# A change to a kernel

A Trainium2 kernel in raw Bass. Each change is traced through the code before it is run; then its result is given, and at the end why.

## The inputs

From the reference program:

~~~python
D_MODEL = 1024
BATCH = 1
SEQ = 512
DEPTH = 1
HEAD_DIM = 64
ATTN_HEADS = 8
ATTN_KV_HEADS = 2
ATTN_GROUP = ATTN_HEADS // ATTN_KV_HEADS
RET_HEADS = 8
ATTN_WIDTH = ATTN_HEADS * HEAD_DIM
KV_WIDTH = ATTN_KV_HEADS * HEAD_DIM
RET_WIDTH = RET_HEADS * HEAD_DIM
MIX_WIDTH = ATTN_WIDTH + RET_WIDTH
IN_PROJ = ATTN_WIDTH + 2 * KV_WIDTH + 4 * RET_WIDTH
WINDOW = 128
BLOCK = 128
RET_CHUNK = 128
ROPE_THETA = 10000.0
D_FF = -(-8 * D_MODEL // (3 * 256)) * 256
EPS = 1e-6
NEG_INF = -1e30
D_FF_2 = 2816
MLSTM_HEADS = 4
MLSTM_DQK = 128
MLSTM_DV = 256
MLSTM_CHUNK = 64
CONV_WIDTH = 4
FOX_HEADS = 16
FOX_DH = 64
FOX_BLOCK = 128
N_MOD = 9
MLSTM_QK = MLSTM_HEADS * MLSTM_DQK
MLSTM_V = MLSTM_HEADS * MLSTM_DV
FOX_W = FOX_HEADS * FOX_DH
MIX_SPLITS = (MLSTM_QK, MLSTM_QK, MLSTM_V, MLSTM_V, MLSTM_HEADS, MLSTM_HEADS, FOX_W, FOX_W, FOX_W, FOX_HEADS, D_MODEL, D_MODEL)
MIX_WIDTH_2 = 2 * MLSTM_QK + 2 * MLSTM_V + 2 * MLSTM_HEADS + 3 * FOX_W + FOX_HEADS + 2 * D_MODEL
def setup_inputs(seed=0):
    out = dict(first_inputs(seed))
    for name, value in second_inputs(seed + 1).items():
        if name != "x":
            out[name + "_2"] = value
    return out
def setup_inputs(seed=0):
    import zlib
    import numpy as np
    out = dict(_drawn_inputs(seed))
    spreads = {}
    factors = {'attn_norm_w': 2.814,
     'q_norm_w': 8.0,
     'k_norm_w': 8.0,
     'attn_sink': 8.0,
     'ret_norm_w': 6.735,
     'ffn_norm_w': 4.19,
     'b_ada_2': 4.579,
     'ffn1_norm_g_2': 8.0,
     'mix_norm_g_2': 8.0,
     'conv_b_2': 64.0,
     'mlstm_norm_g_2': 64.0,
     'fox_q_norm_g_2': 8.0,
     'fox_k_norm_g_2': 8.0,
     'ffn2_norm_g_2': 8.0,
     'conv_w_2': 8.0}
    for name, (base, spread) in spreads.items():
        noise = np.random.default_rng([zlib.crc32(name.encode()), seed]).standard_normal(out[name].shape)
        drawn = base * np.exp(spread * noise) if base else spread * noise
        out[name] = __import__('jax').numpy.asarray(drawn.astype(out[name].dtype))
    for name, factor in factors.items():
        out[name] = (out[name] * factor).astype(out[name].dtype)
    return out
~~~

## The kernel

This version passes the check below. Parts that the changes do not touch are left out, as marked.

~~~python
from contextlib import ExitStack
import numpy as np
import concourse.bass as bass
from concourse import mybir
F32 = mybir.dt.float32
F32R = mybir.dt.float32r
BF16 = mybir.dt.bfloat16
ALU = mybir.AluOpType
ACT = mybir.ActivationFunctionType
AX = mybir.AxisListType
P = 128
S = 512
D = 1024
KC = D // P
NB = S // P
DH = 64
# ... lines 17 to 25 left out
MH = 4
DQK = 128
DV = 256
FH = 16
CONV = 4
# ... lines 31 to 34 left out
N_MLSTM, N_FOX, N_MERGE = 6 * MH, 24, 32
SLAB = {}
TILE = {}
_n = _q = 0
for _name, _count in (("att", N_ATT), ("ret", N_RET), ("out", N_OUT), ("ff0", N_FF), ("down0", N_DOWN),
                      ("ff1", N_FF), ("down1", N_DOWN), ("mlstm", N_MLSTM), ("fox", N_FOX),
                      ("merge", N_MERGE), ("out2", N_OUT), ("ff2", N_FF), ("down2", N_DOWN)):
    SLAB[_name], TILE[_name] = _n, _q
# ... lines 43 to 45 left out
_c = 0
for _name, _count in (("attn_norm", KC), ("ffn_norm", KC), ("ffn1_norm", KC), ("mix_norm", KC), ("ffn2_norm", KC),
                      ("q_norm", 1), ("k_norm", 1), ("ret_norm", RH // 2), ("sink", AH), ("decay_f", RH),
                      ("decay_b", RH), ("b_ada", NMOD * KC), ("b_gates", 1), ("b_mlstm", 6 * MH),
                      ("conv_w", 2 * MH * CONV), ("conv_b", 2 * MH), ("mlstm_norm", 2 * MH), ("b_fox", 24),
                      ("fox_q", FH // 2), ("fox_k", FH // 2), ("b_merge", 16), ("sel", MH), ("selp", FH // 2)):
# ... lines 52 to 59 stand in the diff
    with ctx:
        def sb(name, shape, dt=F32, scope=ctx):
            return scope.enter_context(nc.sbuf_tensor(name, shape, dt))
        sems = {}
        def sem(name):
            if name not in sems:
                sems[name] = ctx.enter_context(nc.semaphore(name))
            return sems[name]
        def primed(count):
            return count + 1
# ... lines 70 to 79 left out
        ident = sb("ident", [P, P])
        ones = sb("ones", [P, P])
# ... lines 82 to 86 left out
        ssum = sb("ssum", [P, S])
# ... lines 88 to 140 left out
        sel = sb("sel", [96, MH, P], BF16, mix)
        selp = sb("selp", [P, 2, P], F32R, mix)
        fsp = sb("fsp", [P, S], F32R, mix)
        mls = ExitStack()
        ghi = sb("ghi", [P, KC * 96], F32R, mls)
        glo = sb("glo", [P, KC * 96], F32R, mls)
        zg = sb("zg", [96, S], F32, mls)
        zt = sb("zt", [96, S], F32, mls)
# ... lines 149 to 177 stand in the diff
        fsq = sb("fsq", [P, 2, S], F32, fox)
        frs = sb("frs", [P, 2, S], F32, fox)
        fq = sb("fq", [P, 2, S], F32, fox)
        fk = sb("fk", [P, 2, S], F32, fox)
        fvraw = sb("fvraw", [P, S], F32, fox)
# ... lines 183 to 193 left out
        mg = sb("mg", [P, 1, S], F32, mix)
        mix.close()
        bank = [ctx.enter_context(nc.psum_tensor(f"bank{i}", [P, S], F32)) for i in range(8)]
        proj = bank[0:2]
        def c1(name, i=0, rows=slice(0, P)):
            if isinstance(i, int):
                return col[rows, COL[name] + i:COL[name] + i + 1]
            return col[rows, bass.ds(i + COL[name], 1)]
# ... lines 202 to 267 left out
                sp.wait_ge(sem("ada_acc"), primed(i * 4 + (r0 + max(s - 1, 0))))
# ... lines 269 to 328 left out
        def _(pe):
            def slab(n, s, b, uses, ih, il, chunks, first=True, last=True, ready=None, part=None):
# ... lines 331 to 335 left out
                for j in range(lo, hi):
# ... lines 337 to 339 left out
                    W = slice(j * P, j * P + P)
                    for a, (w, v) in enumerate(((whi, ih), (whi, il), (wlo, ih))):
                        mm = nc.tensor.matmul(proj[b][:], w[:, s, W], v[:, k, :], start=first and j == 0 and a == 0,
# ... lines 343 to 349 left out
                pe.wait_ge(sem("ssum"), primed((KC - 1) * (r + 1)))
# ... lines 351 to 354 left out
                                 skip_group_check=True).then_inc(sem("norm_sum"), 1)
# ... lines 356 to 391 left out
            pe.wait_ge(sem("ones"), 1)
            def sums_and_turn(p):
                pe.wait_ge(sem("rope_raw"), p + 1)
                pe.wait_ge(sem("rope_out"), primed(p))
                nc.tensor.matmul(bank[5][:], blk[:], rsq[:], start=True, stop=True).then_inc(sem("rope_ss"), 1)
                nc.tensor.matmul(bank[6][:], rot[:], rraw[:, p % 2, :], start=True, stop=True).then_inc(sem("rope_rot"), 1)
            def win_scores(t, b):
                lo, hi = keys(b)
                W = window(2 * b)
# ... lines 401 to 403 left out
                    pe.wait_ge(sem("rope_out"), primed(2))
                else:
                    pe.wait_ge(sem("ret_decayed"), t * 2)
                C = slice(lo * P, (hi + 1) * P)
                for e in range(2):
                    H = slice(e * DH, e * DH + DH)
                    nc.tensor.matmul(bank[2 + e][:, 0:W], qall[H, t, b * P:(b + 1) * P], kf[H, C], start=True, stop=False, skip_group_check=True)
                for e in range(2):
                    dst = bank[2 + e]
# ... lines 413 to 416 left out
                    nc.tensor.matmul(dst[:, W:W + 1], ident[:], c1("sink", t + e * (AH // 2)), start=True, stop=True,
                                     skip_group_check=True).then_inc(sem("scores"), 1)
            def win_turn(t, k):
                pe.wait_ge(sem("probs_scaled"), primed(t * 8 + (k + 1)))
# ... lines 421 to 423 left out
                    pe.wait_ge(sem("rope_out"), primed(t * 2 + QT))
                for j in range(window(k) // P):
                    tr = nc.tensor.transpose(bank[5 + k % 2][:, j * P:(j + 1) * P], prob[:, k % 2, j * P:(j + 1) * P], ident[:])
                tr.then_inc(sem("pT_ready"), 1)
            def win_values(t, b):
# ... lines 429 to 435 left out
                for j in range(hi - lo + 1):
                    for e in range(2):
                        H = slice(e * DH, e * DH + DH)
                        mm = nc.tensor.matmul(bank[7][H, b * P:(b + 1) * P], vtok[:, lo + j, H], pT[:, e, j * P:(j + 1) * P],
# ... lines 440 to 444 left out
                    pe.wait_ge(sem("rope_out"), primed(t * 2 + QT))
# ... lines 446 to 448 left out
            def ret_keys_turn(t):
                pe.wait_ge(sem("rope_out"), primed(t * 2 + (QT + 2)))
                for b in range(NB):
                    tr = nc.tensor.transpose(bank[5][:, b * P:(b + 1) * P], rkf[:, b * P:(b + 1) * P], ident[:])
                tr.then_inc(sem("ret_kT"), 1)
            def ret_scores():
                for b in range(NB):
                    for e in range(2):
                        H, B = slice(e * DH, e * DH + DH), slice(b * P, (b + 1) * P)
                        mm = nc.tensor.matmul(bank[2 + e][:, B], rkf[H, B], rqf[H, B], start=True, stop=True, skip_group_check=True)
                        if b == NB - 1:
                            mm.then_inc(sem("ret_scores"), 1)
            def ret_states(t):
# ... lines 462 to 464 left out
                for e in range(2):
                    for b in range(NB):
                        mm = nc.tensor.matmul(kv[:, e, :, b], kz[:, b, e, :], rvtok[:, b, e * DH:e * DH + DH], start=True, stop=True,
                                              skip_group_check=True)
                mm.then_inc(sem("ret_kv"), 1)
            def ret_inner(t):
                pe.wait_ge(sem("ret_decayed"), t * 2 + 2)
                for b in range(NB):
                    for e in range(2):
                        H, B = slice(e * DH, e * DH + DH), slice(b * P, (b + 1) * P)
                        nc.tensor.matmul(bank[4][H, B], rvtok[:, b, H], prob[:, e, B], start=b == 0, stop=False, skip_group_check=True)
            def ret_cross(t):
# ... lines 477 to 479 left out
                for c in range(NB):
                    for e in range(2):
                        H, C = slice(e * DH, e * DH + DH), slice(c * P, (c + 1) * P)
                        at = 1 + e * NB * DH + c
                        mm = nc.tensor.matmul(bank[4][H, C], rst[:, at:at + NB * (DH - 1) + 1:NB], qx[:, e, C], start=False,
# ... lines 485 to 513 left out
                pe.wait_ge(sem("evac0"), primed(t * 2 + (TILE["ret"] // 2 + 2)))
# ... lines 515 to 537 left out
            pe.wait_ge(sem("evac1"), primed(N_ATT // 2))
# ... lines 539 to 549 left out
            def ff_slab(run, i, s):
                n = SLAB[f"ff{run}"] + s
                uses = (TILE[f"ff{run}"] + s) // 2 - (1 if s < 4 else 0)
                slab(i * 4 + n, s % 2, s % 2, i * 2 + uses, xh, xl, range(KC), ready=("x_lo", KC * (NORM[run] - 1)) if s == 2 else None)
            def ff_tiles(run):
# ... lines 555 to 558 left out
                with pe.Fori(0, FC // 2 - 1) as i:
# ... lines 560 to 566 left out
            pe.wait_ge(sem("gates_split"), 2)
            unscaled(3, lambda k: ghi[:, k * 96:(k + 1) * 96], lambda k: glo[:, k * 96:(k + 1) * 96], bank[4][0:96, :], 2, 1, "gates",
                     rows=96)
            def mlstm_scores(hd, b):
                pe.wait_ge(sem("m_weighted"), primed(hd * NB + max(b - 1, 0)))
                nc.tensor.matmul(bank[2 + b % 2][:, 0:S - b * P], qk[:, 1, b * P:(b + 1) * P], qk[:, 0, b * P:S],
# ... lines 573 to 620 stand in the diff
                pe.wait_ge(sem("probs"), t * 8 + (UA + 2 * b))
                if b == 0:
                    pe.wait_ge(sem("f_qk"), primed(t * 2 + 2))
                    pe.wait_ge(sem("f_sel"), t + 1)
                for e in range(2):
                    H = slice(e * DH, e * DH + DH)
                    nc.tensor.matmul(bank[2 + e][:, 0:W], fq[H, tt, b * P:W], fk[H, tt, 0:W], start=True, stop=False,
                                     skip_group_check=True)
                for e in range(2):
                    H = slice(e * DH, e * DH + DH)
                    nc.tensor.matmul(bank[2 + e][:, 0:W], selp[H, tt, :], fsp[H, 0:W], start=False, stop=False,
                                     skip_group_check=True)
                for e in range(2):
                    nc.tensor.matmul(bank[2 + e][:, W - P:W], identb[:], leb[:], start=False, stop=True,
                                     skip_group_check=True).then_inc(sem("scores"), 1)
            def fox_turn(t, k):
                b = k // 2
                pe.wait_ge(sem("probs_scaled"), primed(t * 8 + (UA + k + 1)))
                pe.wait_ge(sem("pT_copied"), t * 8 + (UA + k - 1))
                for j in range(b + 1):
                    tr = nc.tensor.transpose(bank[5 + k % 2][:, j * P:(j + 1) * P], fprob[:, k % 2, j * P:(j + 1) * P], ident[:])
                tr.then_inc(sem("pT_ready"), 1)
            def fox_values(t, b):
# ... lines 644 to 647 left out
                for j in range(b + 1):
                    for e in range(2):
                        H = slice(e * DH, e * DH + DH)
                        mm = nc.tensor.matmul(bank[7][H, b * P:(b + 1) * P], fv[:, j, H], fpT[:, e, j * P:(j + 1) * P],
# ... lines 652 to 658 left out
            def fox_turn_values(t, i, s):
                pe.wait_ge(sem(f"evac{s % 2}"), primed(i * 3 + (TILE["fox"] + s) // 2 + 1))
                transpose_values(fvraw, bank[4], "f_vT")
            def fox_pair(i, tt, more=True):
                t = i * 2 + tt
                s = 3 * tt + 3
                for b in range(NB):
# ... lines 666 to 671 left out
                    for part in BESIDE[b]:
                        if isinstance(part, tuple):
                            j, lo, hi = part
                            if more:
                                wide("fox", i, 6, s + j, part=(lo, hi))
                            else:
                                ih, il = (yah, yal) if j == 1 else (xh, xl)
                                wide("merge", 0, 4, j, ih=ih, il=il, ready=("m_y", 0) if j == 1 else None, part=(lo, hi))
                        elif more and part < 2:
                            fox_sums(t + 1, i, s + part, part)
# ... lines 682 to 693 stand in the diff
                for tt in range(2):
                    fox_pair(i, tt)
            fox_pair(FH // 4 - 1, 0)
            fox_pair(FH // 4 - 1, 1, more=False)
            wide("merge", 0, 4, 3, ih=ybh, il=ybl, ready=("yb_lo", 0))
            with pe.Fori(0, KC - 1) as m:
# ... lines 700 to 703 left out
            with pe.Fori(0, N_OUT // 2) as i:
                for s in range(2):
                    wide("out2", i, 2, s, ih=mgh, il=mgl, ready=("mg_lo", 0))
# ... lines 707 to 709 left out
        def _(act):
            def split(i, per, n0, k, width):
# ... lines 712 to 715 left out
                nc.scalar.activation(whi[:, s, 0:width], raw[:, s, 0:width], ACT.Copy).then_inc(sem("w_hi"), 1)
# ... lines 717 to 734 left out
                    act.wait_ge(sem("ssum"), primed(m + ((KC - 1) * r - 1)))
                nc.scalar.activation(sqn[:, k, :], chunk(h, m), ACT.Square).then_inc(sem("sq"), 1)
            def inverse_root(name, i, src, dst, width):
                nc.scalar.activation(dst, src, ACT.Ln, scale=1.0 / width, bias=epsc[:]).then_inc(sem(name + "_ln"), 1)
                act.wait_ge(sem(name + "_ln"), i + 1)
                nc.scalar.activation(dst, dst, ACT.Exp, scale=-0.5).then_inc(sem(name + "_rstd"), 1)
# ... lines 741 to 743 left out
                act.wait_ge(sem("norm_sum"), primed(r + 1))
# ... lines 745 to 757 left out
            act.wait_ge(sem("ones"), 1)
# ... lines 759 to 769 left out
            act.wait_ge(sem("norm_sum"), primed(1))
            inverse_root("norm", 0, bank[6][:], rstd[:], D)
            def rope_tile(p):
                act.wait_ge(sem(f"evac{p % 2}"), primed(p // 2 + 1))
                act.wait_ge(sem("rope_out"), primed(max(p - 1, 0)))
                nc.scalar.activation(rsq[:], pT[:, p % 2, :], ACT.Square)
                nc.scalar.activation(rraw[:, p % 2, :], pT[:, p % 2, :], ACT.Identity,
                                     scale=c1("q_norm" if p else "k_norm")).then_inc(sem("rope_raw"), 1)
# ... lines 778 to 781 left out
                    act.wait_ge(sem("rope_out"), primed(p))
                inverse_root("rope", p, bank[5][:], rr[:], DH)
            def win_exps(t, k):
# ... lines 785 to 789 left out
                W = window(k) + 1
                nc.scalar.activation(prob[:, e, 0:W], bank[2 + e][:, 0:W], ACT.Exp, bias=st[:, 1:2],
                                     accum_out=st[:, 2:3]).then_inc(sem("probs"), 1)
# ... lines 793 to 801 left out
            def ret_query_decays(t):
                for d in range(2):
                    at = (t * 2 + d) * P
                    nc.scalar.activation(xi[:, at:at + P], rel[:, (2 + d) * P:(3 + d) * P], ACT.Exp,
                                         scale=lgp[:, d * 4 + t:d * 4 + t + 1]).then_inc(sem("ret_consts"), 1)
            def ret_key_decays():
                for d in range(2):
                    H = slice(d * DH, d * DH + DH)
                    nc.scalar.activation(zeta[:, d * RH:(d + 1) * RH], lg[:, d * RH:(d + 1) * RH], ACT.Exp,
                                         scale=rel[:, 4 * P + d:4 * P + d + 1]).then_inc(sem("ret_consts"), 1)
# ... lines 812 to 839 left out
                act.wait_ge(sem("evac1"), primed(t * 2 + (TILE["ret"] // 2 + 2)))
# ... lines 841 to 888 left out
                        nc.scalar.activation(gsil[:, jj, :], proj[0][:], ACT.Silu).then_inc(sem("evac0"), 1)
# ... lines 890 to 892 left out
                        act.wait_ge(sem("evac1"), primed(i * 2 + (TILE[f"ff{run}"] // 2 + 2 * i0 + jj + 1)))
                        nc.scalar.activation(chunk(acth, j), aprod[:, jj, :], ACT.Copy).then_inc(sem("act_hi"), 1)
                return step
            def ff_first(run):
                n = SLAB[f"ff{run}"]
                act.wait_ge(sem("evac0"), primed(TILE[f"ff{run}"] // 2 + 1))
# ... lines 899 to 910 left out
                nc.scalar.activation(gsil[:, 1, :], proj[0][:], ACT.Silu).then_inc(sem("evac0"), 1)
                split(0, 4, n + 2, 3, WC)
                act.wait_ge(sem("evac1"), primed(TILE[f"ff{run}"] // 2 + 2))
                nc.scalar.activation(chunk(acth, 1), aprod[:, 1, :], ACT.Copy).then_inc(sem("act_hi"), 1)
# ... lines 915 to 920 left out
            def scale_of(r):
                if r == 1:
                    return lambda m: c1("ffn_norm", m)
                return lambda m: scl[:, bass.ds(m + (r - 2) * KC, 1)] if not isinstance(m, int) else scl[:, m + (r - 2) * KC:m + (r - 2) * KC + 1]
# ... lines 925 to 931 left out
            steps("down1", 4, N_DOWN // 4, down_step(3, "down1", scale_of(3)), "mlstm")
            norm(3, shift=3, splits={2: 0})
            act.wait_ge(sem("g_scaled"), 1)
            act.wait_ge(sem("g_bias"), 1)
            nc.scalar.activation(zg[:], zt[:], ACT.Identity, bias=fb[0:96, 2:3]).then_inc(sem("gates_out"), 1)
            nc.scalar.activation(zi[:], zt[64:64 + MH, :], ACT.Identity, bias=fb[64:64 + MH, 2:3]).then_inc(sem("gates_out"), 1)
            act.wait_ge(sem("g_abs"), 1)
# ... lines 939 to 947 stand in the diff
                nc.scalar.activation(qz[:, j, CONV - 1:], proj[j][:], ACT.Identity,
                                     bias=c1("b_mlstm", i * 6 + s)).then_inc(sem(f"evac{j}"), 1)
                split(i, 6, SLAB["mlstm"], s + 2, WC)
            def mlstm_weight(hd, b):
                act.wait_ge(sem("m_weighted"), primed(hd * NB + max(b - 1, 0)))
                a = acol[:, bass.ds(hd + b * MH, 1)]
                if b < NB - 1:
                    nc.scalar.activation(Dm[:, b % 2, P:S - b * P], nM[:, (b + 1) * P:S], ACT.Exp, bias=a)
                nc.scalar.activation(Dm[:, b % 2, 0:P], nMd[:, b * P:(b + 1) * P], ACT.Exp, bias=a).then_inc(sem("m_D"), 1)
            def mlstm_head(hd, more=True, first=False):
                n = SLAB["mlstm"]
                for j in range(2):
                    matmuls(hd * 6 + (n + j + 3))
                    act.wait_ge(sem("m_turned"), primed(hd * 2))
                    nc.scalar.activation(mvT[:, j, :], proj[j][:], ACT.Identity,
# ... lines 963 to 972 stand in the diff
                    act.wait_ge(sem("m_values"), primed(hd * NB))
                    nc.scalar.activation(qk[:, j, :], cv[:, j, :], ACT.Silu).then_inc(sem("m_qk"), 1)
                act.preload_act_table_set("natural_log_exp_and_others")
                matmuls(hd * 6 + (n + 5))
                act.wait_ge(sem("m_gated"), primed(hd * 2))
                nc.scalar.activation(so[:, 0, :], proj[0][:], ACT.Identity,
                                     bias=c1("b_mlstm", hd * 6 + 4)).then_inc(sem("evac0"), 1)
                split(hd, 6, n, 6, WC)
                for j in range(2):
# ... lines 982 to 997 stand in the diff
                nc.scalar.activation(so[:, 1, :], proj[1][:], ACT.Identity,
                                     bias=c1("b_mlstm", hd * 6 + 5)).then_inc(sem("evac1"), 1)
                split(hd, 6, n, 7, WC)
                mlstm_weight(hd, 2)
                mlstm_weight(hd, 3)
                act.preload_act_table(ACT.Sigmoid)
                act.wait_ge(sem("evac1"), primed(hd * 3 + (TILE["mlstm"] // 2 + 3)))
                for j in range(2):
                    nc.scalar.activation(so[:, j, :], so[:, j, :], ACT.Sigmoid).then_inc(sem("m_sig"), 1)
                act.preload_act_table_set("natural_log_exp_and_others")
                if more:
# ... lines 1009 to 1019 stand in the diff
                    fox_tile(0, 0, 1, 1)
                for j in range(2):
                    act.wait_ge(sem("m_gated"), primed(hd * 2 + (j + 1)))
                    nc.scalar.activation(chunk(yah, hd * 2 + j), hn[:, j, :], ACT.Copy).then_inc(sem("m_yhi"), 1)
            def fox_tile(p, i, s, j, later=False):
                matmuls(i * 6 + (SLAB["fox"] + s + 1))
                act.wait_ge(sem("f_qk"), primed(p * 2))
                bias = c1("b_fox", i * 6 + s)
                nc.scalar.activation(fsq[:, j, :], proj[s % 2][:], ACT.Square, bias=bias)
                nc.scalar.activation(fraw[:, j, :], proj[s % 2][:], ACT.Identity, bias=bias).then_inc(sem(f"evac{s % 2}"), 1)
# ... lines 1030 to 1033 left out
            mlstm_head(0, first=True)
            with act.Fori(0, MH - 2) as i:
                mlstm_head(i + 1)
            mlstm_head(MH - 1, more=False)
            UA = AH * NB
            def fox_exps(t, k):
                W = (k // 2 + 1) * P
# ... lines 1041 to 1043 left out
                nc.scalar.activation(fprob[:, k % 2, 0:W], bank[2 + k % 2][:, 0:W], ACT.Exp, bias=st[:, 1:2],
                                     accum_out=st[:, 2:3]).then_inc(sem("probs"), 1)
            def fox_copy(t, k):
                W = (k // 2 + 1) * P
# ... lines 1048 to 1062 left out
                    nc.scalar.activation(br[:, 0, :], proj[1][:], ACT.Copy).then_inc(sem("evac1"), 1)
# ... lines 1064 to 1109 left out
                act.wait_ge(sem("mg"), primed(m + 1))
# ... lines 1111 to 1115 left out
                    act.wait_ge(sem("evac1"), primed(i * 2 + (TILE["merge"] // 2 + j + 1)))
# ... lines 1117 to 1122 left out
            act.wait_ge(sem("evac0"), primed(TILE["merge"] // 2 + 2))
# ... lines 1124 to 1135 left out
        def _(dve):
# ... lines 1137 to 1141 left out
                dve.wait_ge(sem("ssum"), primed(m + (KC - 1) * r))
                V.tensor_tensor(ssum[:], ssum[:], sqn[:, k, :], ALU.add).then_inc(sem("ssum"), 1)
            def clear_sum(r):
                dve.wait_ge(sem("norm_sum"), primed(r))
# ... lines 1146 to 1184 left out
            V.memset(ones[:], 1.0).then_inc(sem("ones"), 1)
# ... lines 1186 to 1212 left out
                    dve.wait_ge(sem("rope_out"), primed(p))
# ... lines 1214 to 1223 left out
                V.tensor_tensor(dst, rt[:, 0, :], rr[:], ALU.mult).then_inc(sem("rope_out"), 1)
# ... lines 1225 to 1230 left out
                    V.tensor_tensor((rqf, rkf)[j][:], rt[:, 0, :], rt[:, 1, :], ALU.add).then_inc(sem("rope_out"), 1)
# ... lines 1232 to 1238 left out
            def ret_queries(t):
                dve.wait_ge(sem("rope_out"), primed(t * 2 + (QT + 1)))
                for e in range(2):
                    H = slice(e * DH, e * DH + DH)
                    for d in range(2):
                        at = xi[:, bass.ds(t * (2 * P) + d * P, P)][H].unsqueeze(1).to_broadcast([DH, NB - 1, P])
                        C = slice((1 - d) * P, (NB - d) * P)
# ... lines 1246 to 1258 left out
            def ret_scans(t):
# ... lines 1260 to 1262 left out
                F, B = slice(0, DH), slice(DH, P)
# ... lines 1264 to 1270 left out
                    dve.wait_ge(sem("probs_scaled"), primed(u + (k - 1)))
# ... lines 1272 to 1276 left out
            def win_scale(t, k):
                st = stat[:, k % 2, :]
                W = window(k)
                dve.wait_ge(sem("probs"), t * 8 + (k + 1))
                V.reciprocal(st[:, 5:6], st[:, 2:3]).then_inc(sem("rden"), 1)
                dve.wait_ge(sem("rden"), t * 8 + (k + 1))
                V.tensor_scalar(prob[:, k % 2, 0:W], prob[:, k % 2, 0:W], st[:, 5:6], None,
                                ALU.mult).then_inc(sem("probs_scaled"), 1)
# ... lines 1285 to 1346 left out
            for e in range(2):
                H = slice(e * DH, e * DH + DH)
# ... lines 1349 to 1396 left out
                dve.wait_ge(sem("evac0"), primed(i * 2 + (TILE[f"ff{run}"] // 2 + 2 * i0 + jj + 1)))
                dve.wait_ge(sem("act_lo"), primed(j + run * FC))
                V.tensor_tensor(aprod[:, jj, :], proj[1][:], gsil[:, jj, :], ALU.mult).then_inc(sem("evac1"), 1)
# ... lines 1400 to 1404 left out
                V.tensor_tensor(aprod[:, 1, :], bank[2][:], rstd[:], ALU.mult).then_inc(sem("evac0"), 1)
# ... lines 1406 to 1408 left out
                V.tensor_tensor(aprod[:, 0, :], bank[3][:], rstd[:], ALU.mult).then_inc(sem("evac1"), 1)
# ... lines 1410 to 1412 left out
                dve.wait_ge(sem("evac1"), primed(TILE[f"ff{run}"] // 2 + 1))
# ... lines 1414 to 1420 left out
                                ALU.subtract).then_inc(sem("act_lo"), 1)
            def ada_part(i, r0, s):
                dve.wait_ge(sem(f"ada_in{s % 2}"), i * 32 + ((r0 + s) // 2 * 16 + 16))
                W = adaw[:, s % 2, :]
                V.scalar_tensor_tensor(W, W, 1.0, crow[:], ALU.mult, ALU.mult,
                                       accum_out=modc[:, bass.ds(i * 4 + (r0 + s), 1)]).then_inc(sem("ada_acc"), 1)
# ... lines 1427 to 1437 left out
            def modulations(r0, r1, v0, v1):
                at = slice(3 * r0 * KC, 3 * r1 * KC)
# ... lines 1440 to 1464 left out
            dve.wait_ge(sem("ada_acc"), primed(4 * ADA0))
# ... lines 1466 to 1480 left out
            with dve.Fori(0, FC // 2 - 1) as i:
                ff_beside_ada(1, i, 4 * ADA0 + 4, 1)
            dve.wait_ge(sem("ada_acc"), primed(NMOD * KC))
# ... lines 1484 to 1488 left out
            V.tensor_tensor(glo[:], gates_raw[:], ghi[:].bitcast(F32), ALU.subtract).then_inc(sem("gates_split"), 1)
            V.memset(qz[:, :, 0:CONV - 1], 0.0).then_inc(sem("pads"), 1)
            def gates_scaled():
                R = slice(0, 96)
                dve.wait_ge(sem("gates"), 1)
                V.tensor_tensor(zt[:], bank[4][R, :], rstd[R, :], ALU.mult).then_inc(sem("g_scaled"), 1)
                shift_column(2, 2, R)
                dve.wait_ge(sem("z_bias"), 3)
                V.tensor_tensor(fb[R, 2:3], fb[R, 2:3], c1("b_gates", rows=R), ALU.add).then_inc(sem("g_bias"), 1)
            norm(3, lambda c: scl[:, KC + c:KC + c + 1], shift=3, beside=gates_scaled)
            V.tensor_tensor(qz[:, 0, CONV - 1:], bank[2][:], rstd[:], ALU.mult).then_inc(sem("evac0"), 1)
            shift_column(0, 3)
            dve.wait_ge(sem("z_bias"), 4)
            dve.wait_ge(sem("evac0"), primed(TILE["mlstm"] // 2 + 1))
            V.tensor_scalar(qz[:, 0, CONV - 1:], qz[:, 0, CONV - 1:], fb[:, 3:4], c1("b_mlstm"), ALU.add,
                            ALU.add).then_inc(sem("m_first"), 1)
            dve.wait_ge(sem("gates_out"), 2)
# ... lines 1506 to 1548 stand in the diff
                    ins = V.tensor_tensor(nMd[:, b * P:(b + 1) * P], nM[:, b * P:(b + 1) * P], ge[:], ALU.add)
                ins.then_inc(sem("m_nMd"), 1)
                for b in range(NB):
                    W = S - b * P
                    dve.wait_ge(sem("m_D"), hd * NB + (b + 1))
                    dve.wait_ge(sem("m_scores"), hd * NB + (b + 1))
# ... lines 1555 to 1589 stand in the diff
            dve.wait_ge(sem("f_rows"), 1)
            for at in (0, 64):
                V.tensor_tensor(fsp[at:at + 16, :], fg, fsp[32:48, :].bitcast(F32), ALU.subtract).then_inc(sem("f_rows"), 1)
            with dve.Fori(0, MH - 1) as hd:
                mlstm_head(hd)
            mlstm_head(MH - 1, more=False)
# ... lines 1596 to 1598 left out
            def fox_scale(t, k):
                st = stat[:, k % 2, :]
                W = (k // 2 + 1) * P
                dve.wait_ge(sem("probs"), t * 8 + (UA + k + 1))
                V.reciprocal(st[:, 5:6], st[:, 2:3]).then_inc(sem("rden"), 1)
                dve.wait_ge(sem("rden"), t * 8 + (UA + k + 1))
                V.tensor_scalar(fprob[:, k % 2, 0:W], fprob[:, k % 2, 0:W], st[:, 5:6], None,
                                ALU.mult).then_inc(sem("probs_scaled"), 1)
            def fox_normed(p, par, j):
                dve.wait_ge(sem("f_rstd"), p * 2 + (j + 1))
                V.scalar_tensor_tensor((fq, fk)[j][:, par, :], fraw[:, j, :], c1(("fox_q", "fox_k")[j], p), frs[:, j, :], ALU.mult,
                                       ALU.mult).then_inc(sem("f_qk"), 1)
            def fox_selector(p, par):
                V.tensor_scalar(selp[:, par, :], ones[:], c1("selp", p), None, ALU.mult).then_inc(sem("f_sel"), 1)
            def fox_pair(i, tt, more=True):
# ... lines 1614 to 1646 left out
                dve.wait_ge(sem("mg"), primed(m))
                dve.wait_ge(sem("evac0"), primed(m * 2 + (TILE["merge"] // 2 + j + 1)))
                V.tensor_tensor(br[:, j, :], proj[1][:], sg[:, j, :], ALU.mult).then_inc(sem("evac1"), 1)
            def merged(m):
                dve.wait_ge(sem("evac1"), primed(m * 2 + (TILE["merge"] // 2 + 2)))
                dve.wait_ge(sem("mg_lo"), primed(m))
                V.tensor_tensor(mg[:, 0, :], br[:, 0, :], br[:, 1, :], ALU.add).then_inc(sem("mg"), 1)
                dve.wait_ge(sem("mg_hi"), m + 1)
                V.tensor_tensor(chunk(mgl, m), mg[:, 0, :], chunk(mgh, m).bitcast(F32), ALU.subtract).then_inc(sem("mg_lo"), 1)
            dve.wait_ge(sem("evac1"), primed(TILE["merge"] // 2 + 1))
# ... lines 1657 to 1669 left out
def constants():
    p = np.arange(P)
    ident = np.eye(P, dtype=np.float32)
# ... lines 1673 to 1698 left out
def kernel(**inputs):
# ... lines 1700 to 1736 left out
    for at, c in gate_rows:
# ... lines 1738 to 1747 left out
    cols = np.concatenate([
# ... lines 1749 to 1767 left out
~~~

## The check

Each version is built for the chip and then run in the instruction-level simulator with its race detector on. The run must end, and the outputs must be finite and agree with the reference within bounds. A version can fail by a data race, a semaphore race, a deadlock, NaN or inf, wrong values, a read of memory that it has not written, or a refusal by the build. The simulator fills memory that was never written with NaN and refuses most reads of bytes that still belong to an earlier tile.

## Change 1, to the kernel above

~~~diff
--- before.py
+++ after.py
@@ -52,8 +52,8 @@
     COL[_name] = _c
     _c += _count
 NCOL = _c
-PRIMED = ("act_lo", "ada_acc", "evac0", "evac1", "f_qk", "m_conv", "m_nMd", "m_out", "m_qk", "m_turned", "m_values",
-          "m_weighted", "m_gated", "m_normed", "m_y", "mg", "mg_lo", "norm_sum", "probs_scaled", "rope_out", "row_split", "ssum",
+PRIMED = ("act_lo", "ada_acc", "evac0", "evac1", "f_qk", "m_conv", "m_nMd", "m_qk", "m_turned", "m_values",
+          "m_weighted", "m_gated", "m_y", "mg", "mg_lo", "norm_sum", "probs_scaled", "rope_out", "row_split", "ssum",
           "w_lo", "x_lo", "y_lo", "yb_lo", "z_lo")
 def build(nc, x_in, cols_in, const_in, rel_in, w_in, wd_in, ada_in, c_in, gates_in, out):
     ctx = ExitStack()
@@ -149,29 +149,31 @@
         zi = sb("zi", [MH, S], F32, mls)
         zrow = sb("zrow", [48, S], F32, mls)
         lf = sb("lf", [48, S], F32, mls)
-        mf = sb("mf", [36, S], F32, mls)
+        mf = sb("mf", [96, S], F32, mls)
         cs = sb("cs", [48, S], F32, mls)
         gsp = sb("gsp", [48, 3, S], BF16, mls)
         msM = sb("msM", [96, S], BF16, mls)
-        msm = sb("msm", [96, S], BF16, mls)
-        arow = sb("arow", [MH, S], F32, mls)
         acol = sb("acol", [P, NB * MH], F32, mls)
+        emmc = sb("emmc", [P, MH * NB], F32, mls)
+        den = sb("den", [P, NB], F32, mls)
+        rden = sb("rden", [P, NB], F32, mls)
+        hss = sb("hss", [P, NB], F32, mls)
+        hrs = sb("hrs", [P, NB], F32, mls)
+        hsc = sb("hsc", [P, NB], F32, mls)
+        hjunk = sb("hjunk", [P, DV], F32, mls)
         qz = sb("qz", [P, 2, S + CONV - 1], F32, mls)
         cv = sb("cv", [P, 2, S], F32, mls)
         qk = sb("qk", [P, 2, S], F32, mls)
         mvT = sb("mvT", [P, 2, S], F32, mls)
-        mv = sb("mv", [P, NB, DV], F32, mls)
+        mv = sb("mv", [P, NB, DV + 1], F32, mls)
         nM = sb("nM", [P, S], F32, mls)
         nMd = sb("nMd", [P, S], F32, mls)
-        emm = sb("emm", [P, S], F32, mls)
         Dm = sb("Dm", [P, 2, S], F32, mls)
         sT = sb("sT", [P, 2, S], F32, mls)
-        hm = sb("hm", [P, 2, S], F32, mls)
-        hsq = cv
+        hm = sb("hm", [P, NB, DV], F32, mls)
         so = sb("so", [P, 2, S], F32, mls)
         mxr = sb("mxr", [P, 2, S], F32, mls)
         hn = mxr
-        hrs = emm
         mls.close()
         fox = ExitStack()
         fraw = sb("fraw", [P, 2, S], F32, fox)
@@ -573,48 +575,53 @@
                                  start=True, stop=True).then_inc(sem("m_scores"), 1)
             def mlstm_values(hd, b):
                 pe.wait_ge(sem("m_weighted"), primed(hd * NB + (b + 1)))
-                if b == 0:
-                    pe.wait_ge(sem("m_emm"), hd + 1)
-                    pe.wait_ge(sem("m_out"), primed(hd * 2))
-                for j in range(3):
-                    w = mv[:, b, j * P:(j + 1) * P] if j < 2 else ones[:]
-                    mm = nc.tensor.matmul(bank[5 + j][:, b * P:S], w, sT[:, b % 2, 0:S - b * P], start=b == 0, stop=b == NB - 1,
-                                          skip_group_check=True)
+                for c in range(b, NB):
+                    mm = nc.tensor.matmul(bank[4 + c][:, 0:DV + 1], sT[:, b % 2, (c - b) * P:(c - b + 1) * P], mv[:, b, :],
+                                          start=b == 0, stop=b == c, skip_group_check=True)
                 mm.then_inc(sem("m_values"), 1)
-            def mlstm_head(hd):
+            def mlstm_turn_back(hd):
+                pe.wait_ge(sem("m_scaled"), hd * NB + NB)
+                for j in range(2):
+                    for c in range(NB):
+                        tr = nc.tensor.transpose(bank[2 + j][:, c * P:(c + 1) * P], hm[:, c, j * P:(j + 1) * P], ident[:])
+                    tr.then_inc(sem("m_back"), 1)
+            def mlstm_head(hd, first=False):
                 head = sel[:, bass.ds(hd, 1), :].rearrange("p a n -> p (a n)")
                 for s in range(2, 5):
                     wide("mlstm", hd, 6, s)
                 for j in range(2):
                     pe.wait_ge(sem(f"evac{j}"), primed(hd * 3 + (TILE["mlstm"] // 2 + 2)))
+                    pe.wait_ge(sem("m_gated"), primed(hd * 2 + j))
                     transpose_values(mvT[:, j, :], bank[2 + j], "m_turned")
                 wide("mlstm", hd, 6, 5, part=(0, KC // 2))
-                pe.wait_ge(sem("sel_ready"), MH)
-                pe.wait_ge(sem("m_rows"), 6)
+                if first:
+                    pe.wait_ge(sem("frow"), 1)
+                    for b in range(NB):
+                        tr = nc.tensor.transpose(bank[6][:, b * 96:(b + 1) * 96], mf[:, b * P:(b + 1) * P], ident[0:96, 0:96])
+                    tr.then_inc(sem("m_cols"), 1)
+                    pe.wait_ge(sem("sel_ready"), MH)
+                    pe.wait_ge(sem("m_rows"), 3)
                 nc.tensor.matmul(bank[4][:], head, msM[:], start=True, stop=True).then_inc(sem("m_bcast"), 1)
-                nc.tensor.matmul(bank[5][:], head, msm[:], start=True, stop=True).then_inc(sem("m_bcast"), 1)
-                for b in range(NB):
-                    tr = nc.tensor.transpose(bank[6][:, b * MH:(b + 1) * MH], arow[:, b * P:(b + 1) * P], ident[0:MH, 0:MH])
-                tr.then_inc(sem("m_acol"), 1)
                 wide("mlstm", hd, 6, 5, part=(KC // 2, KC))
                 pe.wait_ge(sem("m_qk"), primed(hd * 2 + 2))
                 pe.wait_ge(sem("m_v"), hd * 2 + 2)
                 mlstm_scores(hd, 0)
                 mlstm_scores(hd, 1)
-                pe.wait_ge(sem("m_acols"), hd + 1)
+                if first:
+                    pe.wait_ge(sem("m_acols"), 2)
+                    pe.wait_ge(sem("mv_ones"), 1)
                 for b in range(NB):
                     mlstm_values(hd, b)
                     if b + 2 < NB:
                         mlstm_scores(hd, b + 2)
                 wide("mlstm", hd, 6, 6)
                 wide("mlstm", hd, 6, 7, part=(0, 6))
-                pe.wait_ge(sem("m_sq"), hd + 1)
-                nc.tensor.matmul(bank[4][:], ones[:], hsq[:, 0, :], start=True, stop=False)
-                nc.tensor.matmul(bank[4][:], ones[:], hsq[:, 1, :], start=False, stop=True).then_inc(sem("m_ss"), 1)
+                mlstm_turn_back(hd)
                 wide("mlstm", hd, 6, 7, part=(6, KC))
             slab(SLAB["mlstm"] + 1, 1, 1, (TILE["mlstm"] + 1) // 2, xh, xl, range(KC), ready=("x_lo", KC * 2))
-            with pe.Fori(0, MH) as hd:
-                mlstm_head(hd)
+            mlstm_head(0, first=True)
+            with pe.Fori(0, MH - 1) as i:
+                mlstm_head(i + 1)
             UA = AH * NB
             def fox_scores(t, tt, b):
                 W = (b + 1) * P
@@ -682,12 +689,12 @@
                         elif more:
                             fox_scores(t + 1, 1 - tt, 0)
                     fox_values(t, b)
-            pe.wait_ge(sem("m_ln"), MH)
             fox_sums(0, 0, 0, 0)
             wide("fox", 0, 6, 2, part=(0, 2))
             fox_sums(0, 0, 1, 1)
             wide("fox", 0, 6, 2, part=(2, 6))
             pe.wait_ge(sem("f_rows"), 4)
+            pe.wait_ge(sem("m_gated"), primed(MH * 2))
             fox_scores(0, 0, 0)
             wide("fox", 0, 6, 2, part=(6, KC))
             with pe.Fori(0, FH // 4 - 1) as i:
@@ -939,9 +946,6 @@
             nc.scalar.activation(zt[0:48, :], zt[0:48, :], ACT.Exp, scale=-1.0).then_inc(sem("g_exp"), 1)
             act.wait_ge(sem("g_exp"), 1)
             nc.scalar.activation(zt[0:48, :], zt[0:48, :], ACT.Ln, bias=ones[0:48, 0:1]).then_inc(sem("g_ln"), 1)
-            def place_rows(dst, at):
-                for j in range(3):
-                    nc.scalar.activation(dst[32 * j:32 * j + MH, :], gsp[at:at + MH, j, :], ACT.Copy).then_inc(sem("m_rows"), 1)
             def conv_tile(hd, j, i, s):
                 matmuls(i * 6 + (SLAB["mlstm"] + s + 1))
                 act.wait_ge(sem("m_conv"), primed(hd * 2))
@@ -963,10 +967,10 @@
                                          bias=c1("b_mlstm", hd * 6 + (j + 2))).then_inc(sem(f"evac{j}"), 1)
                     split(hd, 6, n, j + 4, WC)
                 if first:
-                    act.wait_ge(sem("rows_clear"), 3)
+                    act.wait_ge(sem("rows_clear"), 2)
                     act.wait_ge(sem("row_split"), primed(3))
-                    place_rows(msM, 0)
-                    place_rows(msm, 32)
+                    for j in range(3):
+                        nc.scalar.activation(msM[32 * j:32 * j + MH, :], gsp[0:MH, j, :], ACT.Copy).then_inc(sem("m_rows"), 1)
                 act.preload_act_table(ACT.Silu)
                 for j in range(2):
                     act.wait_ge(sem("m_conv"), primed(hd * 2 + (j + 1)))
@@ -982,16 +986,18 @@
                     act.wait_ge(sem("m_turned"), primed(hd * 2 + (j + 1)))
                     nc.scalar.activation(mv[:, :, j * P:(j + 1) * P], bank[2 + j][:].rearrange("p (b n) -> p b n", b=NB),
                                          ACT.Copy).then_inc(sem("m_v"), 1)
-                act.wait_ge(sem("m_bcast"), hd * 2 + 1)
+                if first:
+                    act.wait_ge(sem("m_cols"), 1)
+                    cols = bank[6][:, 0:NB * 96].rearrange("p (b n) -> p b n", b=NB)
+                    nc.scalar.activation(acol[:].rearrange("p (b n) -> p b n", b=NB), cols[:, :, 64:64 + MH],
+                                         ACT.Copy).then_inc(sem("m_acols"), 1)
+                    nc.scalar.activation(emmc[:].rearrange("p (n b) -> p b n", b=NB), cols[:, :, 32:32 + MH], ACT.Exp,
+                                         scale=-1.0).then_inc(sem("m_acols"), 1)
+                act.wait_ge(sem("m_bcast"), hd + 1)
                 act.wait_ge(sem("m_nMd"), primed(hd))
                 nc.scalar.activation(nM[:], bank[4][:], ACT.Copy).then_inc(sem("m_nM"), 1)
-                act.wait_ge(sem("m_acol"), hd + 1)
-                nc.scalar.activation(acol[:], bank[6][:, 0:NB * MH], ACT.Copy).then_inc(sem("m_acols"), 1)
-                act.wait_ge(sem("m_bcast"), hd * 2 + 2)
-                act.wait_ge(sem("m_normed"), primed(hd * 2))
-                nc.scalar.activation(emm[:], bank[5][:], ACT.Exp).then_inc(sem("m_emm"), 1)
                 act.wait_ge(sem("m_nMd"), primed(hd + 1))
-                act.wait_ge(sem("m_acols"), hd + 1)
+                act.wait_ge(sem("m_acols"), 2)
                 mlstm_weight(hd, 0)
                 mlstm_weight(hd, 1)
                 matmuls(hd * 6 + (n + 6))
@@ -1009,11 +1015,13 @@
                     conv_tile(hd + 1, 0, hd, 6)
                 else:
                     fox_tile(0, 0, 0, 0)
-                act.wait_ge(sem("m_out"), primed(hd * 2 + 2))
-                nc.scalar.activation(hsq[:, 0, :], hm[:, 0, :], ACT.Square)
-                nc.scalar.activation(hsq[:, 1, :], hm[:, 1, :], ACT.Square).then_inc(sem("m_sq"), 1)
-                act.wait_ge(sem("m_ss"), hd + 1)
-                inverse_root("m", hd, bank[4][:], hrs[:], DV)
+                act.wait_ge(sem("m_values"), primed(hd * NB + NB))
+                act.wait_ge(sem("m_rden"), hd + 1)
+                for c in range(NB):
+                    nc.scalar.activation(hjunk[:], bank[4 + c][:, 0:DV], ACT.Square, scale=rden[:, c:c + 1],
+                                         accum_out=hss[:, c:c + 1]).then_inc(sem("m_sq"), 1)
+                act.wait_ge(sem("m_sq"), hd * NB + NB)
+                inverse_root("m", hd, hss[:], hrs[:], DV)
                 if more:
                     conv_tile(hd + 1, 1, hd, 7)
                 else:
@@ -1506,43 +1514,42 @@
             V.scalar_tensor_tensor(zt[0:48, :], zg[0:48, :], -1.0, zg[0:48, :], ALU.mult, ALU.max).then_inc(sem("g_abs"), 1)
             V.memset(zrow[:], 0.0).then_inc(sem("zeros"), 1)
             V.memset(mf[:], 0.0)
-            for t_ in (msM[:], msm[:], fsp[:].bitcast(F32)):
+            for t_ in (msM[:], fsp[:].bitcast(F32)):
                 V.memset(t_, 0.0).then_inc(sem("rows_clear"), 1)
+            V.memset(mv[:, :, DV:DV + 1], 1.0).then_inc(sem("mv_ones"), 1)
             dve.wait_ge(sem("g_ln"), 1)
             V.scalar_tensor_tensor(lf[:], zg[0:48, :], 0.0, zt[0:48, :], ALU.min, ALU.subtract).then_inc(sem("log_f"), 1)
             dve.wait_ge(sem("zeros"), 1)
             dve.wait_ge(sem("log_f"), 1)
             V.tensor_tensor_scan(cs[:], zrow[:], lf[:], 0.0, ALU.add, ALU.add).then_inc(sem("cum_f"), 1)
-            H4, F4 = slice(0, MH), slice(32, 32 + MH)
+            H4, F4, A4 = slice(0, MH), slice(32, 32 + MH), slice(64, 64 + MH)
             dve.wait_ge(sem("cum_f"), 1)
-            V.tensor_tensor(arow[:], zi[:], cs[H4, :], ALU.subtract).then_inc(sem("arow"), 1)
+            V.tensor_tensor(mf[A4, :], zi[:], cs[H4, :], ALU.subtract).then_inc(sem("arow"), 1)
             dve.wait_ge(sem("arow"), 1)
-            V.tensor_tensor_scan(mf[H4, :], arow[:], arow[:], 0.0, ALU.max, ALU.max).then_inc(sem("mrow"), 1)
+            V.tensor_tensor_scan(mf[H4, :], mf[A4, :], mf[A4, :], 0.0, ALU.max, ALU.max).then_inc(sem("mrow"), 1)
             dve.wait_ge(sem("mrow"), 1)
             V.tensor_tensor(mf[F4, :], cs[H4, :], mf[H4, :], ALU.add).then_inc(sem("frow"), 1)
             dve.wait_ge(sem("frow"), 1)
-            R36 = slice(0, 32 + MH)
-            rest = [mf[R36, :], zt[R36, :], zg[R36, :]]
+            rest = [mf[H4, :], zt[H4, :], zg[H4, :]]
             for j in range(3):
-                V.tensor_copy(gsp[R36, j, :], rest[j]).then_inc(sem("row_split"), 1)
+                V.tensor_copy(gsp[H4, j, :], rest[j]).then_inc(sem("row_split"), 1)
                 if j < 2:
                     dve.wait_ge(sem("row_split"), primed(j + 1))
-                    V.tensor_tensor(rest[j + 1], rest[j], gsp[R36, j, :], ALU.subtract).then_inc(sem("row_rest"), 1)
+                    V.tensor_tensor(rest[j + 1], rest[j], gsp[H4, j, :], ALU.subtract).then_inc(sem("row_rest"), 1)
                     dve.wait_ge(sem("row_rest"), j + 1)
             for g in range(MH):
                 V.tensor_scalar(sel[:, g, :], ones[0:96, :], c1("sel", g, rows=slice(0, 96)), None,
                                 ALU.mult).then_inc(sem("sel_ready"), 1)
-            def convolve(hd):
-                for j in range(2):
-                    dve.wait_ge(sem(f"evac{j}"), primed(hd * 3 + (TILE["mlstm"] // 2 + 1)))
-                    dve.wait_ge(sem("m_qk"), primed(hd * 2))
-                    cw = lambda tap: c1("conv_w", hd * (2 * CONV) + (j * CONV + tap))
-                    V.tensor_scalar(cv[:, j, :], qz[:, j, 0:S], cw(0), c1("conv_b", hd * 2 + j), ALU.mult,
-                                    ALU.add).then_inc(sem("m_tap"), 1)
-                    for tap in range(1, CONV):
-                        dve.wait_ge(sem("m_tap"), hd * (2 * (CONV - 1)) + (j * (CONV - 1) + tap))
-                        V.scalar_tensor_tensor(cv[:, j, :], qz[:, j, tap:tap + S], cw(tap), cv[:, j, :], ALU.mult,
-                                               ALU.add).then_inc(sem("m_tap" if tap < CONV - 1 else "m_conv"), 1)
+            def convolve(hd, j):
+                dve.wait_ge(sem(f"evac{j}"), primed(hd * 3 + (TILE["mlstm"] // 2 + 1)))
+                dve.wait_ge(sem("m_qk"), primed(hd * 2))
+                cw = lambda tap: c1("conv_w", hd * (2 * CONV) + (j * CONV + tap))
+                V.tensor_scalar(cv[:, j, :], qz[:, j, 0:S], cw(0), c1("conv_b", hd * 2 + j), ALU.mult,
+                                ALU.add).then_inc(sem("m_tap"), 1)
+                for tap in range(1, CONV):
+                    dve.wait_ge(sem("m_tap"), hd * (2 * (CONV - 1)) + (j * (CONV - 1) + tap))
+                    V.scalar_tensor_tensor(cv[:, j, :], qz[:, j, tap:tap + S], cw(tap), cv[:, j, :], ALU.mult,
+                                           ALU.add).then_inc(sem("m_tap" if tap < CONV - 1 else "m_conv"), 1)
             def mlstm_head(hd, more=True):
                 dve.wait_ge(sem("m_nM"), hd + 1)
                 for b in range(NB):
@@ -1555,35 +1562,39 @@
                     dve.wait_ge(sem("m_values"), primed(hd * NB + max(b - 1, 0)))
                     V.scalar_tensor_tensor(sT[:, b % 2, 0:W], bank[2 + b % 2][:, 0:W], DQK ** -0.5, Dm[:, b % 2, 0:W], ALU.mult,
                                            ALU.mult).then_inc(sem("m_weighted"), 1)
-                dve.wait_ge(sem("m_values"), primed(hd * NB + NB))
-                dve.wait_ge(sem("m_emm"), hd + 1)
+                for c in range(NB):
+                    dve.wait_ge(sem("m_values"), primed(hd * NB + (c + 1)))
+                    V.tensor_copy(den[:, c:c + 1], bank[4 + c][:, DV:DV + 1]).then_inc(sem("m_den"), 1)
+                dve.wait_ge(sem("m_acols"), 2)
+                dve.wait_ge(sem("m_den"), hd * (NB + 2) + NB)
+                V.scalar_tensor_tensor(rden[:], den[:], -1.0, den[:], ALU.mult, ALU.max).then_inc(sem("m_den"), 1)
+                dve.wait_ge(sem("m_den"), hd * (NB + 2) + (NB + 1))
+                V.tensor_tensor(den[:], rden[:], emmc[:, bass.ds(hd * NB, NB)], ALU.max).then_inc(sem("m_den"), 1)
+                dve.wait_ge(sem("m_den"), hd * (NB + 2) + (NB + 2))
+                V.reciprocal(rden[:], den[:]).then_inc(sem("m_rden"), 1)
+                dve.wait_ge(sem("m_rden"), hd + 1)
+                dve.wait_ge(sem("m_rstd"), hd + 1)
+                V.tensor_tensor(hsc[:], hrs[:], rden[:], ALU.mult).then_inc(sem("m_sc"), 1)
+                dve.wait_ge(sem("m_sc"), hd + 1)
+                for c in range(NB):
+                    V.tensor_scalar(hm[:, c, :], bank[4 + c][:, 0:DV], hsc[:, c:c + 1], None, ALU.mult).then_inc(sem("m_scaled"), 1)
+                if more:
+                    convolve(hd + 1, 0)
+                dve.wait_ge(sem("m_sig"), hd * 2 + 2)
                 dve.wait_ge(sem("m_y"), primed(hd * 2))
-                V.tensor_scalar(mxr[:, 0, :], bank[7][:], -1.0, None, ALU.mult).then_inc(sem("m_den"), 1)
-                dve.wait_ge(sem("m_den"), hd * 4 + 1)
-                V.tensor_tensor(mxr[:, 0, :], mxr[:, 0, :], bank[7][:], ALU.max).then_inc(sem("m_den"), 1)
-                dve.wait_ge(sem("m_den"), hd * 4 + 2)
-                V.tensor_tensor(mxr[:, 0, :], mxr[:, 0, :], emm[:], ALU.max).then_inc(sem("m_den"), 1)
-                dve.wait_ge(sem("m_den"), hd * 4 + 3)
-                V.reciprocal(mxr[:, 1, :], mxr[:, 0, :]).then_inc(sem("m_den"), 1)
-                dve.wait_ge(sem("m_den"), hd * 4 + 4)
                 for j in range(2):
-                    V.tensor_tensor(hm[:, j, :], bank[5 + j][:], mxr[:, 1, :], ALU.mult).then_inc(sem("m_out"), 1)
-                dve.wait_ge(sem("m_rstd"), hd + 1)
-                for j in range(2):
-                    V.scalar_tensor_tensor(hn[:, j, :], hm[:, j, :], c1("mlstm_norm", hd * 2 + j), hrs[:], ALU.mult,
-                                           ALU.mult).then_inc(sem("m_normed"), 1)
-                dve.wait_ge(sem("m_sig"), hd * 2 + 2)
-                dve.wait_ge(sem("m_normed"), primed(hd * 2 + 2))
-                for j in range(2):
-                    V.tensor_tensor(hn[:, j, :], hn[:, j, :], so[:, j, :], ALU.mult).then_inc(sem("m_gated"), 1)
+                    dve.wait_ge(sem("m_back"), hd * 2 + (j + 1))
+                    V.scalar_tensor_tensor(hn[:, j, :], bank[2 + j][:], c1("mlstm_norm", hd * 2 + j), so[:, j, :], ALU.mult,
+                                           ALU.mult).then_inc(sem("m_gated"), 1)
                 if more:
-                    convolve(hd + 1)
+                    convolve(hd + 1, 1)
                 for j in range(2):
                     dve.wait_ge(sem("m_yhi"), hd * 2 + (j + 1))
                     V.tensor_tensor(chunk(yal, hd * 2 + j), hn[:, j, :], chunk(yah, hd * 2 + j).bitcast(F32),
                                     ALU.subtract).then_inc(sem("m_y"), 1)
             dve.wait_ge(sem("m_first"), 1)
-            convolve(0)
+            for j in range(2):
+                convolve(0, j)
             fg = cs[32:48, :]
             V.tensor_copy(fsp[32:48, :], fg).then_inc(sem("f_rows"), 1)
             V.tensor_copy(fsp[96:112, :], fg).then_inc(sem("f_rows"), 1)
~~~

### Trace

1. Hunks in order.
- PRIMED: drops "m_out" and "m_normed"; keeps "m_gated", "m_turned", "m_values", "m_weighted".
- Buffers: mf grows to 96 rows; msm, arow, emm are gone; emmc, den, rden, hss, hrs, hsc, hjunk are new; mv gains a column; hm becomes token-major; the hsq alias of cv goes.
- PE values: matmuls into bank[4+c], c from b to 3, columns 0:257, with sT as stationary operand. New mlstm_turn_back into banks 2 and 3, incrementing "m_back". mlstm_head gains `first`, a "m_gated" wait before each transpose_values, and the mf transposes into bank 6 ("m_cols").
- PE fox start: "m_ln" wait replaced by "m_gated" at primed(MH*2).
- ACT: msM rows only; acol and emmc taken from bank 6 on the first head; Squares with accumulators from banks 4 to 7.
- DVE: rows kept in mf at 0, 32 and 64; den/rden chain; hm scaled per token block; gating reads banks 2 and 3; convolve is split per j.

2. Names removed. "m_out", "m_normed", "m_emm", "m_ss" and "m_acol" had waits in mlstm_values, the ACT head and the DVE head; the diff removes those waits with their increments. "m_ln" is still incremented and waited inside inverse_root. The "rows_clear" target falls from 3 to 2, matching the two-tensor memset loop, and "m_rows" from 6 to 3, matching three copies. These counts agree.

3. Row preparation. `V.memset(mf[:], 0.0)` writes all 96 rows. `V.tensor_tensor(mf[A4, :], zi[:], cs[H4, :], ...)` takes both inputs from partition 0. The scan reads mf[A4] twice, so its inputs share a quadrant as well. The sum mf[F4] reads partition 0 twice. No two-SBUF-input instruction here mixes start quadrants, so the VectorE hang described in the Trainium skill's VectorE page is not in play. The PE transposes wait "frow" >= 1, the last write of mf, and rows never computed hold zero. Nothing here is read unwritten.

4. Bank 6 columns. Four transposes of [96,128] fill 4*96 = 384 of 512 fp32 columns. ACT reads cols[:, :, 64:68] into acol and 32:36 into emmc, then "m_acols" reaches 2. In the first head PE waits "m_acols" >= 2 before mlstm_values writes bank 6. Index check: emmc as "p (n b)" holds head hd at hd*4..hd*4+3, and DVE reads `bass.ds(hd * NB, NB)`. acol is b*4+n, read at `hd + b * MH`. Both agree.

5. Values. For b=0, c runs 0..3 with start=True; for b=3, only c=3, stop true. Output is 257 columns, inside one 512-column bank. Each bank holds one group, so no first_mm clears another group. Column 256 of mv is set to 1.0 by memset, and PE waits "mv_ones". Arithmetic is as intended: bank[4+c][:, 256] is the row sum used as den.

6. Banks 4 to 7 between heads. DVE copies den and ACT squares only after "m_rden" >= hd+1, which follows all the den copies. DVE scales only after "m_rstd". The next head's broadcast into bank 4 comes on PE after `pe.wait_ge(sem("m_scaled"), hd * NB + NB)`. That wait keeps the two heads apart.

7. Banks 2 and 3 at the new wait. In the PE head:
`for j in range(2):` ... `pe.wait_ge(sem("m_gated"), primed(hd * 2 + j))` then `transpose_values(mvT[:, j, :], bank[2 + j], "m_turned")`.
primed(count) is count + 1. Question: can both waits be met before this head's gating? The printed increments of "m_gated" are two per head, in DVE: the scalar_tensor_tensor for j = 0 and 1. The base value is one: ACT's `act.wait_ge(sem("m_gated"), primed(hd * 2 + (j + 1)))` before reading hn[:, j] of the same head needs exactly 1 + 2*hd + j + 1, so the priming is a single count.
- Head 0: value 1 on entry. j=0 needs primed(0) = 1, met. j=1 needs primed(1) = 2, not met.
- Head 1: value would be 3 on entry; j=0 needs 3, j=1 needs 4.
- Head 3: value would be 7; j=0 needs 7, j=1 needs 8.
In every head the j=1 wait asks for that head's own first gating.

8. Who could raise it to 2 in head 0? DVE's gating for j=0 waits `dve.wait_ge(sem("m_back"), hd * 2 + (j + 1))`, that is "m_back" >= 1. "m_back" is incremented only in mlstm_turn_back, which PE issues after mlstm_values and slab parts, all behind the j=1 wait in PE's own stream. So PE waits for DVE, and DVE waits for a later PE instruction.
The chain also stops sooner. ACT's second mv copy waits "m_turned" at primed(0*2 + 2), and the second transpose never issues. Nothing then reaches "m_nM", the copy that opens DVE's head, so DVE is stuck at `dve.wait_ge(sem("m_nM"), hd + 1)`. The cycle holds on every schedule, since it depends only on per-engine program order.
Could a left-out line add to "m_gated"? The DVE and ACT heads that own it stand in the diff, and the ACT count in step 7 would be wrong with an extra increment.

9. Faults that could come before that point. Until the stall in head 0 the new accesses are the memsets, the row chain, the gsp split, msM copies after "row_split" primed(3), and the first transpose into bank 2. gsp is written only in rows H4 and read in rows 0:MH. The mv ones column is disjoint from ACT's columns 0:256. No earlier unordered pair appears.
For the build: SBUF use shrinks (msm, arow and emm leave; hjunk adds 1 KiB). GpSimd is given no PSUM operand, and the new gating reads a single PSUM tensor. No refusal is seen.

10. Remaining places. The fox start wait primed(8) = 9 equals one priming plus eight gatings, consistent. convolve(hd+1, 0) waits evac0 and runs before gating; ACT issues conv_tile(hd+1, 0) before the Squares, so no cycle is added there. Both are moot after step 8.

11. Forecast. The j=1 wait in head 0 needs "m_gated" at 2 while the only source of that count lies behind the wait. The fault is certain on every schedule, and no fault met earlier was found. A deadlock is expected, with PE, ACT and DVE all waiting in the first mLSTM head.

Verdict before the run: it deadlocks (chance of passing: 3 in 100).

### Result

The version deadlocked.

~~~text
DeadlockException: Deadlock detected!
simulate(): machine quiescent with 21 timeline(s) still parked — deadlock:
  core 0 I-3152: parked on SemWait { wait: SyncWait { sync_type: semaphore, id: 111, ant_name: Some("m_gated"), wait_mode: sem_ge_imm, wait_value: Some(2), wait_reg: None }, receive_overhead_ns: 29 }
  core 0 I-612: parked on SemWait { wait: SyncWait { sync_type: semaphore, id: 140, ant_name: Some("w_hi"), wait_mode: sem_ge_reg, wait_value: None, wait_reg: Some("Pool_tmp_609") }, receive_overhead_ns: 35 }
  core 0 I-6151: parked on SemWait { wait: SyncWait { sync_type: semaphore, id: 108, ant_name: Some("m_turned"), wait_mode: sem_ge_imm, wait_value: Some(3), wait_reg: None }, receive_overhead_ns: 8 }
[cut]
~~~

## Why change 1 failed

Another version passed the same check. Against the failing version:

~~~diff
--- before.py
+++ after.py
@@ -160,7 +160,6 @@
         hss = sb("hss", [P, NB], F32, mls)
         hrs = sb("hrs", [P, NB], F32, mls)
         hsc = sb("hsc", [P, NB], F32, mls)
-        hjunk = sb("hjunk", [P, DV], F32, mls)
         qz = sb("qz", [P, 2, S + CONV - 1], F32, mls)
         cv = sb("cv", [P, 2, S], F32, mls)
         qk = sb("qk", [P, 2, S], F32, mls)
@@ -591,7 +590,7 @@
                     wide("mlstm", hd, 6, s)
                 for j in range(2):
                     pe.wait_ge(sem(f"evac{j}"), primed(hd * 3 + (TILE["mlstm"] // 2 + 2)))
-                    pe.wait_ge(sem("m_gated"), primed(hd * 2 + j))
+                    pe.wait_ge(sem("m_gated"), primed(hd * 2))
                     transpose_values(mvT[:, j, :], bank[2 + j], "m_turned")
                 wide("mlstm", hd, 6, 5, part=(0, KC // 2))
                 if first:
@@ -1018,7 +1017,8 @@
                 act.wait_ge(sem("m_values"), primed(hd * NB + NB))
                 act.wait_ge(sem("m_rden"), hd + 1)
                 for c in range(NB):
-                    nc.scalar.activation(hjunk[:], bank[4 + c][:, 0:DV], ACT.Square, scale=rden[:, c:c + 1],
+                    spent = Dm[:, c // 2, c % 2 * DV:c % 2 * DV + DV]
+                    nc.scalar.activation(spent, bank[4 + c][:, 0:DV], ACT.Square, scale=rden[:, c:c + 1],
                                          accum_out=hss[:, c:c + 1]).then_inc(sem("m_sq"), 1)
                 act.wait_ge(sem("m_sq"), hd * NB + NB)
                 inverse_root("m", hd, hss[:], hrs[:], DV)
~~~

The PE head contains `pe.wait_ge(sem("m_gated"), primed(hd * 2 + j))` ahead of each `transpose_values(mvT[:, j, :], bank[2 + j], "m_turned")`. `primed(count)` returns count + 1, so in head 0 the j=1 wait needs 2. That is the `wait_value: Some(2)` of I-3152. "m_gated" holds its priming of 1 and next rises at head 0's own DVE gating, which waits "m_back" >= 1. PE issues "m_back" in `mlstm_turn_back(hd)`, later in the same stream. The second transpose never issues, so I-6151 stays parked on "m_turned" >= 3, which is `primed(hd * 2 + (j + 1))` at hd=0, j=1. I-612 on "w_hi" is likely the weight pipeline backing up behind PE.

The second hunk of the repair, `primed(hd * 2)`, cures it: both transposes then wait only for the previous head's two gatings, which still keeps them off banks 2 and 3 until those reads end. The other hunks, which move the Square's discarded output from hjunk, one buffer that all four Squares of a head write, into a separate slice of Dm for each, do not bear on the deadlock.

The rule comes from the code: a wait cannot be met by an increment that depends on a later instruction of the same engine. A chip would hang too; the Trainium skill's page on debugging hangs names unsatisfiable semaphore waits as a cause.

The trace in hindsight. Steps 7 and 8 decided it: the j=1 wait needs 2 in head 0, and the only source of that count lies behind it. The message confirms both values, "m_gated" at 2 and "m_turned" at 3. Recounted: the priming of 1 and two gatings per head give 1, 3, 5, 7 on entry, against 2, 4, 6, 8 needed at j=1. Step 10's primed(8) = 9 also holds. The result settles that no left-out line adds to "m_gated" in time, the doubt raised in step 8. That transpose_values increments "m_turned" rested on its argument, since its body is left out; I-6151 fits that. Whether later heads run cleanly with hjunk was not run.

To carry over. When a new wait inside a per-head loop guards reuse of a PSUM bank, compute its value for the first head at every inner index and check that the needed increment does not depend on work this engine issues later.
